# A change to a kernel

A Trainium2 kernel in raw Bass. Each change is traced through the code before it is run; then its result is given, and at the end why.

## The inputs

From the reference program:

~~~python
D_MODEL = 1024
BATCH = 1
SEQ = 512
DEPTH = 2
N_A_LAYERS = DEPTH // 2
N_B_LAYERS = DEPTH - N_A_LAYERS
CONV_WIDTH = 31
N_HEADS = 16
HEAD_DIM = D_MODEL // N_HEADS
D_FF = 4 * D_MODEL
D_PLE = 256
Q_BLOCK = 128
EPS = 1e-6
NEG_BIG = -1e30
DEPTH_2 = 1
LRU_WIDTH = 512
LRU_HEADS = 8
LRU_HEAD_DIM = LRU_WIDTH // LRU_HEADS
LRU_CONV = 4
LRU_C = 8.0
MOBA_HEADS = 8
MOBA_HEAD_DIM = 64
MOBA_WIDTH = MOBA_HEADS * MOBA_HEAD_DIM
MOBA_BLOCK = 256
MOBA_TOPK = 3
MOBA_Q_CHUNK = 16
MEM_LEN = 256
XATTN_HEADS = 4
XATTN_HEAD_DIM = 128
XATTN_WIDTH = XATTN_HEADS * XATTN_HEAD_DIM
N_BRANCH = 3
IN_COLS = 2 * LRU_WIDTH + 3 * MOBA_WIDTH + XATTN_WIDTH + N_BRANCH * D_MODEL
D_FF_2 = 3 * D_MODEL
FFN_CONV = 3
NORM_EPS = 1e-6
_drawn_inputs = setup_inputs
def setup_inputs(seed=0):
    out = dict(first_inputs(seed))
    for name, value in second_inputs(seed + 1).items():
        if name != "x":
            out[name + "_2"] = value
    return out
def setup_inputs(seed=0):
    import zlib
    import numpy as np
    out = dict(_drawn_inputs(seed))
    spreads = {}
    factors = {'mix_norm': 2.74,
     'conv_b_pw1': 5.219,
     'conv_b_dw': 2.767,
     'conv_ln_b': 5.596,
     'kv_norm': 4.45,
     'ple_norm': 8.0,
     'mix_norm_gain_2': 3.655,
     'lru_b_a_2': 29.157,
     'lru_b_x_2': 8.0,
     'mem_norm_gain_2': 8.0,
     'ffn_norm_gain_2': 10.471,
     'ffn_conv_b_2': 29.439,
     'final_norm_gain_2': 22.872,
     'lru_conv_b_2': 3.156}
    for name, (base, spread) in spreads.items():
        noise = np.random.default_rng([zlib.crc32(name.encode()), seed]).standard_normal(out[name].shape)
        drawn = base * np.exp(spread * noise) if base else spread * noise
        out[name] = __import__('jax').numpy.asarray(drawn.astype(out[name].dtype))
    for name, factor in factors.items():
        out[name] = (out[name] * factor).astype(out[name].dtype)
    return out
~~~

## The kernel

This version passes the check below. Parts that the changes do not touch are left out, as marked.

~~~python
from contextlib import ExitStack
import concourse.bass as bass
from concourse import mybir
F32 = mybir.dt.float32
F32R = mybir.dt.float32r
BF16 = mybir.dt.bfloat16
ALU = mybir.AluOpType
ACT = mybir.ActivationFunctionType
AX = mybir.AxisListType
P = 128
S = 512
D = 1024
KB = D // P
# ... lines 14 to 19 stand in the diff
NEG = -1e30
ATANH = [1.0 / (2 * k + 1) for k in range(1, 9)]
PARAM_BLOCKS = [
    ("mix0", 8), ("mix1", 8), ("b_a1", 8), ("b_g1", 8), ("w_dw", 8 * TAPS), ("b_dw", 8), ("ln_g", 8), ("ln_b", 8),
    ("b_pw2", 8), ("kv", 8), ("ffn0", 8), ("ffn1", 8), ("ple0", 8), ("ple1", 8), ("final1", 8),
    ("mix2", 8), ("lru_w", 16), ("lru_b", 4), ("lru_ba", 4), ("lru_bx", 4), ("lam", 4), ("memg", 8),
    ("ffn2", 8), ("cw", 24 * 3), ("cb", 24), ("final2", 8), ("slope", 8), ("b_f", 1),
]
COL, _n = {}, 0
for _name, _k in PARAM_BLOCKS:
    COL[_name] = _n
    _n += _k
NPARAM = _n
class Pos:
    def __init__(self, const, step=0, i=0):
        self.const, self.step, self.i = const, step, i
    def at(self, d=0):
        return self.const + d + self.step * self.i
    def slot(self, ring, d=0):
        return (self.const + d) % ring
    def turns(self, ring, d=0):
        assert self.step % ring == 0
        return (self.const + d) // ring + (self.step // ring) * self.i
    def plus(self, d):
        return Pos(self.const + d, self.step, self.i)
# ... lines 45 to 49 left out
        self.count[name] = base + n
        return base
def build(nc, hbm, out, upto=None):
    led = Ledger()
    def phase(slabs=0, blks=0, **more):
        at = {"slab": led.take("slab", slabs), "blk": led.take("blk", blks)}
# ... lines 56 to 64 stand in the diff
    ffn, proj, gate = [None, None], [None, None], [None, None]
    def plan_ffn(l):
        ffn[l] = phase(slabs=32, blks=64, full=32, split=40, sq=8, acc=7, norm=1, stat=1)
        proj[l] = phase(slabs=1, blks=8)
        gate[l] = phase(slabs=4, blks=8, sg=8, gm=8, hg=8, split=8 if l == 0 else 0, sq=8, acc=7, norm=1, stat=1)
    plan_ffn(0)
    kvsplit = phase(split=8)
    gq = phase(slabs=4, blks=8)
    gk = phase(slabs=4, blks=8)
    gv = phase(slabs=4, blks=16)
    fox = phase(split=8, step=64, unit=8)
    wo = phase(slabs=4, blks=8, split=8, sq=8, acc=7, norm=1, stat=1)
    p_split[1] = phase(split=1)
# ... lines 78 to 95 left out
    with ExitStack() as ctx:
        def sb(name, shape, dt=F32, where=ctx):
            return where.enter_context(nc.sbuf_tensor(name, shape, dt))
        def sem(name):
            return ctx.enter_context(nc.semaphore(name))
        with ExitStack() as early:
            b_hi = sb("b_hi", [P, KB, S], F32R, early)
            b_lo = sb("b_lo", [P, KB, S], F32R, early)
# ... lines 104 to 106 left out
        A, B = (a_hi, a_lo), (b_hi, b_lo)
# ... lines 108 to 110 left out
        par = sb("par", [P, NPARAM])
        inv_d = sb("inv_d", [P, P])
        ident, identb, tri = sb("ident", [P, P]), sb("identb", [P, P], BF16), sb("tri", [P, P], BF16)
        T = sb("T", [P, 4, S])
        U = sb("U", [P, 2, S])
        acc_sq, sqb = sb("acc_sq", [P, S]), sb("sqb", [P, 2, S])
        rstd, var = sb("rstd", [P, S]), sb("var", [P, S])
        mkv = sb("mkv", [P, 4 * S])
        mk = mkv[:, 0:4 * MEM].rearrange("p (c s) -> p c s", c=4)
        mv = mkv[:, 4 * MEM:].rearrange("p (t n) -> p t n", t=2)
        rcol, colv = sb("rcol", [P, QB]), sb("colv", [P, QB])
        nmax, rsum, rinv = sb("nmax", [P, 2]), sb("rsum", [P, 4]), sb("rinv", [P, 4])
        sp = sb("sp", [P, 8, 4])
# ... lines 124 to 129 stand in the diff
            v_s, qT = sb("v_s", [P, QB, D], F32, lb), sb("qT", [P, KB, S], F32, lb)
            with ExitStack() as lb1:
                wf = sb("wf", [P, KB, 16], F32, lb1)
                wf_hi, wf_lo = sb("wf_hi", [P, KB, P], F32R, lb1), sb("wf_lo", [P, KB, P], F32R, lb1)
            fbias = sb("fbias", [P, 2, S], F32, lb)
        with ExitStack() as lf:
            big1 = sb("big1", [P, KB, S], F32, lf)
            p_raw1 = sb("p_raw1", [P, 2, S], F32, lf)
            p_hi1, p_lo1 = sb("p_hi1", [P, 2, S], F32R, lf), sb("p_lo1", [P, 2, S], F32R, lf)
        with ExitStack() as lc:
            merged = sb("merged", [P, KB, S], F32, lc)
            with ExitStack() as c1:
                qx = sb("qx", [P, 4, S], F32, c1)
            with ExitStack() as c2:
                xap = sb("xap", [P, 4, S + 3], F32, c2)
                ga = sb("ga", [P, 4, S], F32, c2)
                xc = sb("xc", [P, 4, S], F32, c2)
                wga, wgx = sb("wga", [P, 4, P], F32, c2), sb("wgx", [P, 4, P], F32, c2)
            with ExitStack() as c3:
                qm, vm = sb("qm", [P, 4, S], F32, c3), sb("vm", [P, QB, HALF], F32, c3)
                mbias = sb("mbias", [P, 2, 7 * P], F32, c3)
                dist = sb("dist", [P, 7 * P], F32, c3)
        with ExitStack() as ld:
            gpad = sb("gpad", [P, 2, S + 2], F32, ld)
        km = mkv[:, :].rearrange("p (c s) -> p c s", c=4)
        bigs, p_raw, p_hi, p_lo = (big, big1), (p_raw0, p_raw1), (p_hi0, p_hi1), (p_lo0, p_lo1)
        prob, probT = T[:, 0:2, :], T[:, 2:4, :]
# ... lines 157 to 162 stand in the diff
        raw_ready = [sem(f"raw_ready{i}") for i in range(2)]
        w_hi_done, w_lo_done = sem("w_hi_done"), sem("w_lo_done")
        blk_done = sem("blk_done")
        evac = [sem(f"evacuated{i}") for i in range(4)]
        hi_done, lo_done = sem("hi_done"), sem("lo_done")
        x_ready = [sem(f"x_ready{i}") for i in range(4)]
        par_ready, mem_ready = sem("par_ready"), sem("mem_ready")
        p_ready, wf_ready, wg_ready = sem("p_ready"), sem("wf_ready"), sem("wg_ready")
        const_ready, wf_zero, wg_zero, pad_zero = sem("const_ready"), sem("wf_zero"), sem("wg_zero"), sem("pad_zero")
        sq_done, acc_done, stat_done, var_done, rstd_done = (
            sem("sq_done"), sem("acc_done"), sem("stat_done"), sem("var_done"), sem("rstd_done"))
        eps_done = sem("eps_done")
        col_stat, col_eps, col_var, col_done = sem("col_stat"), sem("col_eps"), sem("col_var"), sem("col_done")
# ... lines 176 to 181 stand in the diff
        mean_done, centred, csq_done, cvar_done, normed = (
            sem("mean_done"), sem("centred"), sem("csq_done"), sem("cvar_done"), sem("normed"))
        gm_done, hg_done, fin_done = sem("gated"), sem("h_gated"), sem("fin_done")
        f_stat, f_v, f_exp, f_stored, f_chain = (
            sem("f_stat"), sem("f_v"), sem("f_exp"), sem("f_stored"), sem("f_chain"))
        wf_split, wf_hi_done, silu_done = sem("wf_split"), sem("wf_hi_done"), sem("silu_done")
        qk_copied, bias_ready = sem("qk_copied"), [sem(f"bias_ready{i}") for i in range(2)]
        scored, biased, exped, transposed, pt_copied, pv_done, o_done, ot_done, sum_inv = (
            sem("scored"), sem("biased"), sem("exped"), sem("transposed"), sem("pt_copied"), sem("pv_done"),
            sem("o_done"), sem("ot_done"), sem("sum_inv"))
        xa_c, l_gate, l_act, l_chain, l_u, l_y = (
            sem("xa_conv"), sem("lru_gate_mm"), sem("lru_act"), sem("lru_chain"), sem("lru_u"), sem("lru_y"))
        step_open = sem("step_open")
        sp_e, sp_chain = sem("sp_exp"), sem("sp_chain")
        g_chain, gelu_done = sem("g_chain"), sem("gelu_done")
        dist_ready, mb_ready = sem("dist_ready"), sem("mb_ready")
        out_ready, stored = sem("out_ready"), sem("stored")
        def col(name, k, n=1):
            return par[:, COL[name] + k:COL[name] + k + n]
        def f32(ap):
            return ap.bitcast(F32)
        block = ctx.enter_context(nc.Block())
        @block.sync
        def _(sp_e_):
            q = sp_e_
            def slab(pos, first):
                s = pos.slot(2)
                if not first:
                    q.wait_ge(w_lo_done, pos.at(-1))
                q.dma_start(raw[:, s], hbm["w"][pos.at()] if isinstance(pos.at(), int)
                            else hbm["w"][bass.ds(pos.at(), 1)].rearrange("a p n -> p (a n)")
                            ).then_inc(raw_ready[s], 16)
            def slabs(a, b):
                while a < 2:
                    slab(Pos(a), True)
                    a += 1
                if (b - a) % 2:
                    slab(Pos(a), False)
                    a += 1
                if b > a:
                    with q.Fori(0, (b - a) // 2) as i:
                        slab(Pos(a, 2, i), False)
                        slab(Pos(a + 1, 2, i), False)
            q.dma_start(par[:], hbm["par"]).then_inc(par_ready, 16)
            for c in range(4):
# ... lines 227 to 234 stand in the diff
            q.dma_start(wf[:], hbm["wf"]).then_inc(wf_ready, 16)
            slabs(gk["slab"], gv["slab"] + 2)
            q.wait_ge(f_v, 3)
            q.dma_start(negc_hbm, T[0:16, 3]).then_inc(f_stored, 16)
            q.wait_ge(f_stored, 16)
            def fox_bias(j, hh, first):
# ... lines 241 to 243 left out
            def negc_row(r):
                src = negc_hbm[bass.ds(r, 1), :] if not isinstance(r, int) else negc_hbm[r:r + 1, :]
# ... lines 246 to 252 left out
            q.wait_ge(lo_done, fox["split"] + 8)
            q.dma_start(p_raw1[:], hbm["p"][1]).then_inc(p_ready, 16)
            slabs(wo["slab"] + 2, gxg["slab"])
            for t, name in ((wga, "w_a"), (wgx, "w_x")):
                q.wait_ge(wg_zero, 2)
                for hh in range(2):
                    q.dma_start(t[64 * hh:64 * hh + 64, :, 64 * hh:64 * hh + 64],
                                hbm[name][:, hh].rearrange("j i o -> i j o")).then_inc(wg_ready, 16)
# ... lines 261 to 267 left out
        def _(g):
# ... lines 269 to 271 left out
            g.memset(inv_d[:], 1.0 / D).then_inc(const_ready, 1)
            g.memset(upad[:, :, 0:TAPS - 1], 0.0).then_inc(pad_zero, 1)
# ... lines 274 to 279 left out
            def slab(pos):
                s = pos.slot(2)
                g.wait_ge(w_hi_done, pos.at(1))
                g.tensor_tensor(w_lo[:, s], raw[:, s], f32(w_hi[:, s]), ALU.subtract).then_inc(w_lo_done, 1)
            def slabs(a, b):
                if (b - a) % 2:
                    slab(Pos(a))
                    a += 1
                if b > a:
                    with g.Fori(0, (b - a) // 2) as i:
                        slab(Pos(a, 2, i))
                        slab(Pos(a + 1, 2, i))
            def copies(q_of, k_of, at, n, base, slabs_before):
# ... lines 293 to 301 left out
                        g.tensor_copy(qs[lo:hi, :], q_of(lo, hi, j)).then_inc(qk_copied, 1)
                        g.wait_ge(qk_copied, base + 4 * j + 2 * hh + 1)
                        g.tensor_copy(ks[lo:hi, :], k_of(lo, hi, j)).then_inc(qk_copied, 1)
                one(0, True)
                with g.Fori(1, n) as j:
                    one(j, False)
# ... lines 308 to 318 stand in the diff
            g.wait_ge(lo_done, xat["split"] + 4)
            g.memset(wga[:], 0.0).then_inc(wg_zero, 1)
            g.memset(wgx[:], 0.0).then_inc(wg_zero, 1)
            g.memset(xap[:, :, 0:3], 0.0).then_inc(pad_zero, 1)
            slabs(gxg["slab"] + 0, br[1]["slab"] + 1)
            g.wait_ge(lo_done, lru["split"] + 4)
# ... lines 325 to 328 left out
            g.wait_ge(evac[3], last // 4 + 1)
            copies(dyn(qm), dyn(km), mob, 4, 32, br[1]["slab"] + 1)
            slabs(br[1]["slab"] + 1, ffn2["slab"])
            g.wait_ge(lo_done, mrg["split"] + 8)
            g.memset(gpad[:, :, 0:2], 0.0).then_inc(pad_zero, 1)
            slabs(ffn2["slab"], NS)
        def wait_blk(eng, pos, c):
            eng.wait_ge(blk_done, pos.at(c + 1))
        def wait_evac(eng, pos, c):
            eng.wait_ge(evac[pos.slot(4, c)], pos.turns(4, c) + 1)
        @block.tensor
        def _(pe):
            def free_bank(pos, c):
                b = pos.slot(4, c)
                if pos.const + c >= 4:
                    pe.wait_ge(evac[b], pos.turns(4, c))
# ... lines 345 to 349 left out
            def slab_ws(sp_, bp, x, k0=0, kk=8, n=S, ready=None, hook=None):
                s = sp_.slot(2)
                cc = 16 // kk
                pe.wait_ge(w_lo_done, sp_.at(1))
                for c in range(cc):
                    b = free_bank(bp, c)
                    for k in range(kk):
                        if ready is not None and c == 0:
                            pe.wait_ge(lo_done, ready.at(k + 1))
# ... lines 359 to 364 left out
            def slab_xs(sp_, bp, x, tiles):
                s = sp_.slot(2)
                pe.wait_ge(w_lo_done, sp_.at(1))
                for t in range(tiles):
                    b = free_bank(bp, t)
                    for k in range(8):
                        xh, xl = x[0][:, k, t * P:t * P + P], x[1][:, k, t * P:t * P + P]
                        wh, wl = w_hi[:, s, k * 256:k * 256 + 256], w_lo[:, s, k * 256:k * 256 + 256]
                        m = three(gp[:, b, 0:256], xh, xl, wh, wl, k == 0, k == 7)
                    m.then_inc(blk_done, 1)
            def gemm(at, x, n_slabs=4, hook=None, ready=None, off=0, boff=None, **kw):
# ... lines 376 to 382 left out
                if n_slabs > a:
# ... lines 384 to 386 left out
                    else:
                        with pe.Fori(0, (n_slabs - a) // 2) as i:
                            for s in range(2):
                                slab_ws(Pos(at["slab"] + off + a + s, 2, i), Pos(at["blk"] + boff + 2 * (a + s), 4, i), x, **kw)
            def stat(at, src_ready):
                pe.wait_ge(acc_done, src_ready)
                pe.matmul(ms[:, 0, :], inv_d[:], acc_sq[:], start=True, stop=True).then_inc(stat_done, 1)
            def col_stats():
                for t in range(QB):
                    m = pe.matmul(ms[:, 1, t:t + 1], acc_sq[:, t * P:t * P + P], inv_d[:, 0:1],
# ... lines 397 to 427 stand in the diff
                src = pw2 if l == 0 else wo
                gemm(f, X, ready=src["split"], hook=lambda: stat(f, src["acc"] + 7))
                with pe.Fori(0, 3) as i:
                    for s in range(8):
                        down = s < 4
                        slab_ws(Pos(f["slab"] + 4 + s, 8, i), Pos(f["blk"] + 8 + 2 * s, 16, i),
# ... lines 434 to 440 stand in the diff
            def kv_stats():
                stat(gq, gate[0]["acc"] + 7)
                col_stats()
            gemm(gq, B, ready=gate[0]["split"], hook=kv_stats)
            pe.wait_ge(lo_done, kvsplit["split"] + 8)
            pe.wait_ge(wf_split, 1)
            for k in range(8):
                m = three(ms[:, 2, :], wf_hi[:, k], wf_lo[:, k], a_hi[:, k], a_lo[:, k], k == 0, k == 7)
            m.then_inc(f_stat, 1)
            gemm(gk, A)
            with pe.Fori(0, 2) as i:
                for s in range(2):
                    slab_xs(Pos(gv["slab"] + s, 2, i), Pos(gv["blk"] + 4 * s, 8, i), A, 4)
            def attention(at, n, s_read, n_of, scores, v_of, vw, before_unit, looped):
# ... lines 455 to 476 left out
                def O_(pos, j, up):
                    pe.wait_ge(o_done, pos.at(per))
                    if not isinstance(j, int) or j > 0:
                        pe.wait_ge(lo_done, up)
# ... lines 481 to 509 left out
                pe.wait_ge(lo_done, at["split"] + n)
# ... lines 511 to 539 left out
            def branch(n, k0, ysplit, kn):
                at = br[n]
                for half in range(2):
# ... lines 543 to 545 left out
                    pe.wait_ge(lo_done, ysplit + kn)
# ... lines 547 to 550 left out
            for j, (at, s) in enumerate(((gqm, 0), (gqm, 1), (gkm, 0), (gkm, 1))):
# ... lines 552 to 554 left out
                pe.matmul(ms[:, 0, :], wga[:, j], xc[:, j], start=True, stop=True).then_inc(l_gate, 1)
                pe.matmul(ms[:, 1, :], wgx[:, j], xc[:, j], start=True, stop=True).then_inc(l_gate, 1)
# ... lines 557 to 566 left out
            src = wout
# ... lines 568 to 579 left out
        def _(act):
            def next_w(sp_, bp):
                if not sp_.step and sp_.const + 1 >= NS:
                    return
                s = sp_.slot(2, 1)
                act.wait_ge(raw_ready[s], 16 * (sp_.turns(2, 1) + 1))
                if bp.const > 0:
                    act.wait_ge(blk_done, bp.at())
                act.activation(w_hi[:, s], raw[:, s], ACT.Copy).then_inc(w_hi_done, 1)
            def next_of(at, s, bs=None):
                next_w(Pos(at["slab"] + s), Pos(at["blk"] + (2 * s if bs is None else bs)))
            def square(c, at):
                if c >= 3:
                    act.wait_ge(acc_done, at["acc"] + c - 2)
                dst = acc_sq[:] if c == 0 else sqb[:, c % 2]
                act.activation(dst, h[:, c], ACT.Square).then_inc(sq_done, 1)
            def prep(c, X, gain, at, ready):
                ready()
                square(c, at)
                act.activation(X[0][:, c], h[:, c], ACT.Copy, scale=col(gain, c)).then_inc(hi_done, 1)
            def finish_norm(at):
                act.wait_ge(var_done, at["norm"] + 1)
                act.activation(rstd[:], var[:], ACT.Sqrt).then_inc(rstd_done, 1)
# ... lines 603 to 605 left out
            act.wait_ge(par_ready, 16)
            for c in range(8):
                prep(c, A, "mix0", x0, lambda: act.wait_ge(x_ready[c // 2], 16))
                if c == 1:
                    act.wait_ge(raw_ready[0], 16)
                    act.activation(w_hi[:, 0], raw[:, 0], ACT.Copy).then_inc(w_hi_done, 1)
# ... lines 612 to 658 stand in the diff
                    act.wait_ge(lo_done, ln["split"] + k - 1)
                act.activation(U[:, k % 2], big[:, k], ACT.Silu, bias=col("ln_b", k), scale=col("ln_g", k)).then_inc(silu_done, 1)
                act.wait_ge(silu_done, k + 1)
                act.activation(b_hi[:, k], U[:, k % 2], ACT.Copy).then_inc(hi_done, 1)
            def add_and_prep(at, X, gain, split_at=None, bp0=None):
                for s in range(4):
                    next_of(at, s)
# ... lines 666 to 669 left out
            def up_hi(f, sp_, bp, fu, H_, k):
                next_w(sp_, bp)
                for c in range(2):
                    act.wait_ge(full, fu.at(k + c + 1))
                    act.activation(H_[0][:, k + c], U[:, (k + c) % 2], ACT.Copy).then_inc(hi_done, 1)
            def ffn_layer(l, X, H_):
                f = ffn[l]
                fu = f["full"]
                for s in range(4):
                    sp_, bp = Pos(f["slab"] + s), Pos(f["blk"] + 2 * s)
                    if s == 0:
                        next_w(sp_, bp)
                        finish_norm(pw2 if l == 0 else wo)
                        for c in range(2):
                            act.wait_ge(full, fu + c + 1)
                            act.activation(H_[0][:, c], U[:, c % 2], ACT.Copy).then_inc(hi_done, 1)
# ... lines 686 to 698 left out
                for c in range(8):
                    bp = Pos(proj[l]["blk"])
                    wait_blk(act, bp, c)
                    act.activation(bigs[l][:, c], gp[:, bp.slot(4, c)], ACT.Copy).then_inc(evac[bp.slot(4, c)], 1)
                g = gate[l]
                for c in range(9):
                    if c < 8:
# ... lines 706 to 710 left out
                        act.activation(T[:, c % 2], T[:, c % 2], ACT.Sigmoid).then_inc(sg_done, 1)
# ... lines 712 to 719 left out
            for s in range(4):
# ... lines 721 to 724 left out
                for k in range(3 * s, min(3 * s + 3, 8)):
                    act.activation(a_hi[:, k], h[:, k], ACT.Copy, scale=col("kv", k)).then_inc(hi_done, 1)
                if s == 2:
                    act.wait_ge(wf_ready, 16)
                    act.wait_ge(wf_zero, 2)
                    act.activation(wf_hi[:, :, 0:16], wf[:], ACT.Copy).then_inc(wf_hi_done, 1)
# ... lines 731 to 737 left out
            def attention(at, X, k0, n, per, looped, exp, pt_w, boundary=None):
# ... lines 739 to 750 left out
                def H_(j):
                    act.wait_ge(ot_done, at["unit"] + j + 1)
                    dst = X[0][:, k0 + j] if isinstance(j, int) else X[0][:, bass.ds(k0 + j, 1)].rearrange("p a s -> p (a s)")
# ... lines 754 to 775 left out
            def head_exp(s):
                w = (s % 4 + 1) * P
                return act.activation(prob[:, s % 2, 0:w], prob[:, s % 2, 0:w], ACT.Exp, scale=-1.0,
                                      bias=nmax[:, s % 2:s % 2 + 1], accum_out=rsum[:, s % 4:s % 4 + 1])
# ... lines 780 to 795 left out
            def x_exp(s):
                return act.activation(prob[:, s % 2, 0:MEM], ms[:, s % 2, 0:MEM], ACT.Exp,
                                      bias=nmax[:, s % 2:s % 2 + 1], accum_out=rsum[:, s % 4:s % 4 + 1])
# ... lines 799 to 851 left out
            for k in range(8):
                act.wait_ge(gm_done, br[1]["gm"] + 8 if k == 0 else br[1]["gm"] + 8)
                act.activation(a_hi[:, k], merged[:, k], ACT.Copy).then_inc(hi_done, 1)
            add_and_prep(wout, B, "ffn2")
            f = ffn2
            def gu(sp_, bp, gl, fu, k):
# ... lines 858 to 863 left out
                bias = col("cb", k) if not gl.step else par[:, bass.ds(COL["cb"] + 8 + k + 8 * i, 1)]
                act.activation(T[:, k % 2], T[:, k % 2], ACT.Gelu_apprx_tanh, bias=bias).then_inc(gelu_done, 1)
                act.wait_ge(full, fu.at(k + 1))
                act.activation(a_hi[:, k], U[:, k % 2], ACT.Copy).then_inc(hi_done, 1)
# ... lines 868 to 882 left out
        def _(v):
            def tt(o, a, b, op):
                return v.tensor_tensor(o, a, b, op)
            def stt(o, a, s, b, op0, op1):
                return v.scalar_tensor_tensor(o, a, s, b, op0, op1)
            def low(at, n, o, full_ap, hi):
                v.wait_ge(hi_done, at + n + 1)
                tt(o, full_ap, f32(hi), ALU.subtract).then_inc(lo_done, 1)
            def low_h(at, k, X, gain):
                v.wait_ge(hi_done, at["split"] + (k if at is not None else 0) + 1)
                stt(X[1][:, k], h[:, k], col(gain, k), f32(X[0][:, k]), ALU.mult, ALU.subtract).then_inc(lo_done, 1)
            def add_square(at, k):
# ... lines 895 to 897 left out
                if k >= 2:
                    v.wait_ge(acc_done, at["acc"] + k - 1)
                tt(acc_sq[:], acc_sq[:], sqb[:, k % 2], ALU.add).then_inc(acc_done, 1)
            def prep(at, k, X, gain, soff=0):
                v.wait_ge(hi_done, at["split"] + soff + k + 1)
                stt(X[1][:, k], h[:, k], col(gain, k), f32(X[0][:, k]), ALU.mult, ALU.subtract).then_inc(lo_done, 1)
                add_square(at, k)
            def finish_var(at):
                v.wait_ge(eps_done, at["norm"] + 1)
                v.reciprocal(var[:], var[:]).then_inc(var_done, 1)
            def norm(at):
                v.wait_ge(stat_done, at["stat"] + 1)
                if at["norm"]:
                    v.wait_ge(rstd_done, at["norm"])
                v.tensor_scalar(var[:], ms[:, 0], EPS, None, ALU.add).then_inc(eps_done, 1)
                finish_var(at)
            def norm_col(n):
                v.wait_ge(col_stat, n + 1)
                v.tensor_scalar(colv[:], ms[:, 1, 0:QB], EPS, None, ALU.add).then_inc(col_eps, 1)
                v.wait_ge(col_eps, n + 1)
                v.reciprocal(colv[:], colv[:]).then_inc(col_var, 1)
            def scaled(o, bp, c, rows=P):
                wait_blk(v, bp, c)
                b = bp.slot(4, c)
                tt(o, gp[:, b], rstd[:], ALU.mult).then_inc(evac[b], 1)
            v.wait_ge(par_ready, 16)
# ... lines 924 to 943 stand in the diff
                for s in range(2):
                    v.wait_ge(sg_done, u0.at(s + 1))
# ... lines 946 to 965 stand in the diff
            for k in range(8):
                tt(big[:, k], big[:, k], ms[:, 1], ALU.subtract).then_inc(centred, 1)
            v.wait_ge(cvar_done, 8)
            v.tensor_scalar(var[:], ms[:, 2], EPS, None, ALU.add).then_inc(eps_done, 1)
            finish_var(ln)
            v.wait_ge(rstd_done, ln["norm"] + 1)
            for k in range(9):
                if k < 8:
                    tt(big[:, k], big[:, k], rstd[:], ALU.mult).then_inc(normed, 1)
                if k >= 1:
                    low(ln["split"], k - 1, b_lo[:, k - 1], U[:, (k - 1) % 2], b_hi[:, k - 1])
            for k in range(9):
                if k < 8:
                    bp = Pos(pw2["blk"])
                    wait_blk(v, bp, k)
                    stt(h[:, k], gp[:, bp.slot(4, k)], col("b_pw2", k), h[:, k], ALU.add, ALU.add).then_inc(evac[bp.slot(4, k)], 1)
                if k >= 1:
                    prep(pw2, k - 1, A, "ffn0")
            def up_block(bp, c, fu, spl, H_, k):
                scaled(T[:, k % 4], bp, c)
                wait_evac(v, bp, c)
                stt(U[:, k % 2], T[:, k % 4], 0.0, T[:, k % 4], ALU.max, ALU.mult).then_inc(full, 1)
                if k >= 1:
                    low_hid(spl, H_, k - 1)
            def low_hid(spl, H_, k):
                v.wait_ge(hi_done, spl.at(k + 1))
                tt(H_[1][:, k], U[:, k % 2], f32(H_[0][:, k]), ALU.subtract).then_inc(lo_done, 1)
            def add_h(bp, k):
                wait_blk(v, bp, k)
                b = bp.slot(4, k)
                tt(h[:, k], gp[:, b], h[:, k], ALU.add).then_inc(evac[b], 1)
            def ffn_layer(l, X, H_):
# ... lines 998 to 1020 left out
                for c in range(9):
                    if c < 7:
                        scaled(T[:, (c + 1) % 2], bp, c + 1)
                    if c < 8:
                        v.wait_ge(sg_done, g["sg"] + c + 1)
                        tt(T[:, 2 + c % 2], T[:, c % 2], bigs[l][:, c], ALU.mult).then_inc(gm_done, 1)
                        v.wait_ge(gm_done, g["gm"] + c + 1)
                        tt(h[:, c], h[:, c], T[:, 2 + c % 2], ALU.add).then_inc(hg_done, 1)
# ... lines 1029 to 1135 left out
            def head_bias(b_of, ready):
                def bias(j, s):
# ... lines 1138 to 1210 left out
            for j in range(4):
                scaled(ga[:, j], Pos(gxg["blk"] + 4), j)
                for t in range(4):
                    src = xap[:, j, t:t + S]
# ... lines 1215 to 1302 left out
            for k in range(8):
                stt(h[:, k], h[:, k], col("final2", k), rstd[:], ALU.mult, ALU.mult).then_inc(out_ready, 1)
# ... lines 1305 to 1308 left out
def _slabs(i):
    import numpy as np
    out = []
    def plain(w, c0=0, c1=None, rows=8):
        per = 16 // rows
        c1 = w.shape[1] if c1 is None else c1
        for c in range(c0, c1, per * P):
            out.append(_tiles(w, rows, [c + P * n for n in range(per)]))
    def pairs(w0, w1, cols0, cols1):
        for a, b in zip(cols0, cols1):
            out.append(np.concatenate([w0[:, a:a + P], w1[:, b:b + P]], axis=1)
                       .reshape(8, P, 2 * P).transpose(1, 0, 2).reshape(P, SLAB))
    pw1 = i["conv_w_pw1"][0]
    pairs(pw1, pw1, range(0, D, P), range(D, 2 * D, P))
    plain(i["w_mem_kv_2"][0])
    plain(i["conv_w_pw2"][0])
    def ffn(l):
        for c in range(4):
            plain(i["ffn_w1"][l], c * D, (c + 1) * D)
            plain(i["ffn_w2"][l][c * D:(c + 1) * D])
        plain(i["ple_w_proj"][l], rows=2)
        plain(i["ple_w_gate"][l])
    ffn(0)
    plain(i["attn_w_q"][0])
    plain(i["w_kvf"], 0, 2 * D)
    plain(i["attn_w_o"][0])
    ffn(1)
    w = i["w_in_2"][0]
    plain(w, 5 * HALF, 6 * HALF)
    def branch(n):
        for half in range(2):
            c = 6 * HALF + n * D + half * HALF
            plain(w, c, c + HALF)
            plain(i["w_branch_2"][0, n], half * HALF, (half + 1) * HALF, rows=4)
    branch(2)
    plain(w, 0, 2 * HALF)
    plain(w, 2 * HALF, 5 * HALF)
    branch(0)
    branch(1)
    plain(i["w_out_2"][0])
    for c in range(3):
        pairs(i["w_ffn_gate_2"][0], i["w_ffn_up_2"][0], range(c * D, (c + 1) * D, P), range(c * D, (c + 1) * D, P))
        plain(i["w_ffn_down_2"][0][c * D:(c + 1) * D])
    return np.stack(out)
def _params(i):
    import numpy as np
    def cols(*vs):
        return np.concatenate([np.asarray(v).reshape(-1, P).T for v in vs], axis=1)
    b1 = i["conv_b_pw1"][0]
    slope = np.broadcast_to((2.0 ** -np.arange(1.0, 9.0)).astype(np.float32), (P, 8))
    b_f = np.zeros((P, 1), np.float32)
    b_f[0:16, 0] = i["b_f"]
    parts = {
        "mix0": cols(i["mix_norm"][0]), "mix1": cols(i["mix_norm"][1]), "b_a1": cols(b1[:D]), "b_g1": cols(b1[D:]),
        "w_dw": cols(*i["conv_w_dw"][0]), "b_dw": cols(i["conv_b_dw"][0]), "ln_g": cols(i["conv_ln_g"][0]),
        "ln_b": cols(i["conv_ln_b"][0]), "b_pw2": cols(i["conv_b_pw2"][0]), "kv": cols(i["kv_norm"]),
        "ffn0": cols(i["ffn_norm"][0]), "ffn1": cols(i["ffn_norm"][1]), "ple0": cols(i["ple_norm"][0]),
        "ple1": cols(i["ple_norm"][1]), "final1": cols(i["final_norm"]), "mix2": cols(i["mix_norm_gain_2"][0]),
        "lru_w": cols(*i["lru_conv_w_2"][0]), "lru_b": cols(i["lru_conv_b_2"][0]),
        "lru_ba": cols(i["lru_b_a_2"][0].reshape(-1)), "lru_bx": cols(i["lru_b_x_2"][0].reshape(-1)),
        "lam": cols(i["lru_lambda_2"][0]), "memg": cols(i["mem_norm_gain_2"][0]), "ffn2": cols(i["ffn_norm_gain_2"][0]),
        "cw": cols(*i["ffn_conv_w_2"][0]), "cb": cols(i["ffn_conv_b_2"][0]), "final2": cols(i["final_norm_gain_2"]),
        "slope": slope, "b_f": b_f,
    }
    return np.concatenate([parts[n] for n, _ in PARAM_BLOCKS], axis=1)
def _major(a):
    return a.reshape(a.shape[0], -1, P).transpose(2, 1, 0)
def kernel(**inputs):
    import numpy as np
    import concourse.bacc as bacc
# ... lines 1379 to 1385 stand in the diff
    }
    arrays = {k: np.ascontiguousarray(a) for k, a in arrays.items()}
    nc = bacc.Bacc("TRN2", target_bir_lowering=False, num_devices=1)
    hbm = {k: nc.dram_tensor(k + "_hbm", a.shape, mybir.dt.from_np(a.dtype), kind="ExternalInput").ap()
           for k, a in arrays.items()}
    out = nc.dram_tensor("out_hbm", (P, KB, S), F32, kind="ExternalOutput").ap()
    build(nc, hbm, out)
    r = run_bass_kernel_spmd(nc, [{k + "_hbm": a for k, a in arrays.items()}], core_ids=[0])
    got = r.results[0]["out_hbm"]
    return np.ascontiguousarray(got.transpose(2, 1, 0).reshape(1, S, D))
~~~

## The check

Each version is built for the chip and then run in the instruction-level simulator with its race detector on. The run must end, and the outputs must be finite and agree with the reference within bounds. A version can fail by a data race, a semaphore race, a deadlock, NaN or inf, wrong values, a read of memory that it has not written, or a refusal by the build. The simulator fills memory that was never written with NaN and refuses most reads of bytes that still belong to an earlier tile.

## Change 1, to the kernel above

~~~diff
--- before.py
+++ after.py
@@ -14,6 +14,7 @@
 QB = S // P
 SLAB = 16 * P
 TAPS = 31
+POOL_TAPS = 10
 EPS = 1e-6
 MEM = 256
 HALF = 512
@@ -56,9 +57,8 @@
         at.update({k: led.take(k, n) for k, n in more.items()})
         return at
     x0 = phase(split=8, sq=8, acc=7, norm=1, stat=1)
-    memp = phase(split=1)
-    p_split = [phase(split=1), None]
-    pw1 = phase(slabs=8, blks=16, sg=8, conv=2 * TAPS * 4)
+    p_split = [None, None]
+    pw1 = phase(slabs=8, blks=16, sg=8)
     memkv = phase(slabs=4, blks=8)
     ln = phase(split=8, norm=1)
     pw2 = phase(slabs=4, blks=8, split=8, sq=8, acc=7, norm=1, stat=1)
@@ -124,6 +124,8 @@
         with ExitStack() as la:
             big = sb("big", [P, KB, S], F32, la)
             upad = sb("upad", [P, 2, S + TAPS - 1], F32, la)
+            pool_sum = sb("pool_sum", [P, 2, S], F32, la)
+            mem_raw = sb("mem_raw", [P, KB, MEM], F32, la)
             p_raw0 = sb("p_raw0", [P, 2, S], F32, la)
             p_hi0, p_lo0 = sb("p_hi0", [P, 2, S], F32R, la), sb("p_lo0", [P, 2, S], F32R, la)
         with ExitStack() as lb:
@@ -157,6 +159,8 @@
         o_sb = U[:, 0, :].rearrange("p (t n) -> p t n", t=QB)
         qs, ks = sqb[:, 0, :], sqb[:, 1, :]
         dt_i = mybir.dt.int32
+        mem_sq = big[:, 4:8].rearrange("p a (k s) -> p (a k) s", s=MEM)
+        CONV_OPS = 2 * (TAPS - POOL_TAPS + 1)
         gp = ctx.enter_context(nc.psum_tensor("gp", [P, 4, S], F32))
         ms = ctx.enter_context(nc.psum_tensor("ms", [P, 4, S], F32))
         negc_hbm = nc.dram_tensor("negc_scratch", (16, S), F32, kind="Internal").ap()
@@ -176,6 +180,8 @@
         msq_done, mstat_done, mvar_done, mrstd_done, mscaled = (
             sem("msq_done"), sem("mstat_done"), sem("mvar_done"), sem("mrstd_done"), sem("mscaled"))
         meps_done = sem("meps_done")
+        mp_hi, mp_lo = sem("mem_p_hi"), sem("mem_p_lo")
+        tap_done, pool_conv = sem("tap_product"), sem("pool_conv")
         full = sem("full")
         sg_done = sem("sigmoid_done")
         u_done, conv_done = sem("u_done"), sem("conv_done")
@@ -227,8 +233,8 @@
                 q.dma_start(h[:, 2 * c:2 * c + 2], hbm["x"][:, 2 * c:2 * c + 2]).then_inc(x_ready[c], 16)
                 if c == 0:
                     slab(Pos(0), True)
-            q.dma_start(T[:].rearrange("p a b -> p (a b)"), hbm["mem"]).then_inc(mem_ready, 16)
             slab(Pos(1), True)
+            q.dma_start(mem_raw[:], hbm["mem"]).then_inc(mem_ready, 16)
             q.dma_start(p_raw0[:], hbm["p"][0]).then_inc(p_ready, 16)
             slabs(2, gk["slab"])
             q.wait_ge(hg_done, gate[0]["hg"] + 8)
@@ -308,11 +314,28 @@
                 g.wait_ge(qk_copied, base + 4 * n)
             def dyn(t):
                 return lambda lo, hi, j: t[lo:hi, j, :] if isinstance(j, int) else t[lo:hi, bass.ds(j, 1), :].rearrange("p a s -> p (a s)")
-            slabs(0, gk["slab"] - 4)
+            def add_taps(i):
+                for t in range(1, POOL_TAPS):
+                    for s in range(2):
+                        g.wait_ge(tap_done, 2 * POOL_TAPS * i + 2 * t + s + 1)
+                        if t >= 2:
+                            g.wait_ge(pool_conv, 2 * (POOL_TAPS - 1) * i + 2 * t + s - 3)
+                        g.tensor_tensor(pool_sum[:, s], pool_sum[:, s], sqb[:, s], ALU.add).then_inc(pool_conv, 1)
+            slabs(0, 4)
+            add_taps(0)
+            g.wait_ge(mp_hi, 1)
+            g.tensor_tensor(b_lo[:, :, 0:MEM], mem_raw[:], f32(b_hi[:, :, 0:MEM]), ALU.subtract).then_inc(mp_lo, 1)
+            g.wait_ge(mp_hi, 2)
+            g.tensor_tensor(p_lo0[:], p_raw0[:], f32(p_hi0[:]), ALU.subtract).then_inc(mp_lo, 1)
+            with g.Fori(1, 4) as i:
+                for s in range(2):
+                    slab(Pos(2 + s, 2, i))
+                add_taps(i)
+            slabs(10, gq["slab"] + 1)
             g.wait_ge(hg_done, gate[0]["hg"] + 8)
             g.memset(f32(wf_hi[:]), 0.0).then_inc(wf_zero, 1)
             g.memset(f32(wf_lo[:]), 0.0).then_inc(wf_zero, 1)
-            slabs(gk["slab"] - 4, wo["slab"] + 1)
+            slabs(gq["slab"] + 1, wo["slab"] + 1)
             g.wait_ge(f_stored, 16)
             copies(dyn(qT), dyn(kT), fox, 8, 0, wo["slab"] + 1)
             slabs(wo["slab"] + 1, gxg["slab"] + 0)
@@ -397,31 +420,29 @@
                                   start=True, stop=True, skip_group_check=True)
                 m.then_inc(col_stat, 1)
             pe.wait_ge(const_ready, 7)
-            def first_stats():
-                stat(x0, x0["acc"] + 7)
+            def memory_stat():
                 pe.wait_ge(msq_done, 1)
                 for k in range(8):
-                    m = pe.matmul(ms[:, 3, 0:MEM], inv_d[:], big[:].rearrange("p a b -> p (a b)")[:, k * MEM:(k + 1) * MEM],
-                                  start=(k == 0), stop=(k == 7))
+                    m = pe.matmul(ms[:, 1, 0:MEM], inv_d[:], mem_sq[:, k], start=(k == 0), stop=(k == 7))
                 m.then_inc(mstat_done, 1)
             for s in range(2):
                 slab_ws(Pos(s), Pos(2 * s), A, ready=Pos(x0["split"]) if s == 0 else None,
-                        hook=first_stats if s == 0 else None)
+                        hook=memory_stat if s else lambda: stat(x0, x0["acc"] + 7))
             with pe.Fori(0, 3) as i:
                 for s in range(2):
                     slab_ws(Pos(2 + s, 2, i), Pos(4 + 2 * s, 4, i), A)
-            pe.wait_ge(lo_done, memp["split"] + 1)
+            pe.wait_ge(mp_lo, 1)
             for s in range(2):
                 slab_ws(Pos(memkv["slab"] + s), Pos(memkv["blk"] + 2 * s), B, n=MEM)
-            for s in range(2):
-                slab_xs(Pos(memkv["slab"] + 2 + s), Pos(memkv["blk"] + 4 + 2 * s), B, 2)
-            for k in range(8):
-                pe.wait_ge(conv_done, 62 * (k // 2 + 1))
+            for k in range(8):
+                pe.wait_ge(conv_done, CONV_OPS * (k // 2 + 1))
                 m = pe.matmul(ms[:, 1, :], inv_d[:], big[:, k], start=(k == 0), stop=(k == 7))
             m.then_inc(mean_done, 1)
+            slab_xs(Pos(memkv["slab"] + 2), Pos(memkv["blk"] + 4), B, 2)
             for k in range(8):
                 pe.wait_ge(csq_done, k + 1)
                 pe.matmul(ms[:, 2, :], inv_d[:], sqb[:, k % 2], start=(k == 0), stop=(k == 7)).then_inc(cvar_done, 1)
+            slab_xs(Pos(memkv["slab"] + 3), Pos(memkv["blk"] + 6), B, 2)
             gemm(pw2, B, ready=ln["split"])
             def ffn_layer(l, X, H_):
                 f = ffn[l]
@@ -434,7 +455,10 @@
                                 H_ if down else X, ready=Pos(f["split"], 8, i) if s == 0 else None)
                 for s in range(4):
                     slab_ws(Pos(f["slab"] + 28 + s), Pos(f["blk"] + 56 + 2 * s), H_, ready=Pos(f["split"] + 24) if s == 0 else None)
-                pe.wait_ge(lo_done, p_split[l]["split"] + 1)
+                if l == 0:
+                    pe.wait_ge(mp_lo, 2)
+                else:
+                    pe.wait_ge(lo_done, p_split[l]["split"] + 1)
                 slab_ws(Pos(proj[l]["slab"]), Pos(proj[l]["blk"]), (p_hi[l], p_lo[l]), kk=2)
                 gemm(gate[l], X, ready=f["split"] + 32, hook=lambda: stat(gate[l], f["acc"] + 7))
             ffn_layer(0, A, B)
@@ -612,47 +636,62 @@
             next_w(Pos(0), Pos(0))
             finish_norm(x0)
             act.wait_ge(mem_ready, 16)
-            bigf, Tf = big[:].rearrange("p a b -> p (a b)"), T[:].rearrange("p a b -> p (a b)")
-            act.activation(bigf[:, 0:8 * MEM], Tf, ACT.Square).then_inc(msq_done, 1)
+            act.activation(mem_sq, mem_raw[:], ACT.Square).then_inc(msq_done, 1)
+            def pw1_gates(bp, pcol):
+                for s in range(2):
+                    wait_evac(act, bp, 2 * s + 1)
+                    act.activation(T[:, 2 * s + 1], T[:, 2 * s + 1], ACT.Sigmoid, bias=pcol("b_g1", s, 0)).then_inc(sg_done, 1)
+            def tap_products(i, pcol):
+                for t in range(POOL_TAPS):
+                    for s in range(2):
+                        src = upad[:, s, t:t + S]
+                        if t == 0:
+                            act.wait_ge(u_done, 2 * i + s + 1)
+                            m = act.activation(pool_sum[:, s], src, ACT.Identity, scale=pcol("w_dw", s, 0), bias=pcol("b_dw", s, 0))
+                        else:
+                            if t >= 2:
+                                act.wait_ge(pool_conv, 2 * (POOL_TAPS - 1) * i + 2 * t + s - 3)
+                            m = act.activation(sqb[:, s], src, ACT.Copy, scale=pcol("w_dw", s, 8 * t))
+                        m.then_inc(tap_done, 1)
+            def col0(n, s, o):
+                return col(n, o + s)
+            next_w(Pos(1), Pos(2))
+            pw1_gates(Pos(0), col0)
+            next_w(Pos(2), Pos(4))
+            tap_products(0, col0)
+            next_w(Pos(3), Pos(6))
             act.wait_ge(mvar_done, 1)
             act.activation(U[:, 0, 0:MEM], var[:, 0:MEM], ACT.Sqrt).then_inc(mrstd_done, 1)
             act.wait_ge(mscaled, 8)
-            act.activation(b_hi[:, :, 0:MEM], Tf.rearrange("p (k s) -> p k s", k=8), ACT.Copy).then_inc(hi_done, 1)
+            act.activation(b_hi[:, :, 0:MEM], mem_raw[:], ACT.Copy).then_inc(mp_hi, 1)
             act.wait_ge(p_ready, 16)
-            act.activation(p_hi0[:], p_raw0[:], ACT.Copy).then_inc(hi_done, 1)
-            def pw1_gate(s, sp_, bp, n, skip=False):
-                if not skip:
-                    next_w(sp_, bp)
-                wait_evac(act, bp, 1)
-                act.activation(T[:, 2 * s + 1], T[:, 2 * s + 1], ACT.Sigmoid,
-                               bias=col("b_g1", n)).then_inc(sg_done, 1)
-            for s in range(2):
-                pw1_gate(s, Pos(s), Pos(2 * s), s, skip=(s == 0))
-            with act.Fori(0, 3) as i:
-                for s in range(2):
-                    sp_, bp = Pos(2 + s, 2, i), Pos(4 + 2 * s, 4, i)
-                    next_w(sp_, bp)
-                    wait_evac(act, bp, 1)
-                    act.activation(T[:, 2 * s + 1], T[:, 2 * s + 1], ACT.Sigmoid,
-                                   bias=par[:, bass.ds(COL["b_g1"] + 2 + s + 2 * i, 1)]).then_inc(sg_done, 1)
-            for s in range(2):
-                next_of(memkv, s)
-                for c in range(2):
-                    bp = Pos(memkv["blk"] + 2 * s)
-                    wait_blk(act, bp, c)
-                    act.activation(mk[:, 2 * s + c, :], gp[:, bp.slot(4, c), 0:MEM], ACT.Copy).then_inc(evac[bp.slot(4, c)], 1)
-            for s in range(2):
-                next_of(memkv, 2 + s)
+            act.activation(p_hi0[:], p_raw0[:], ACT.Copy).then_inc(mp_hi, 1)
+            with act.Fori(1, 4) as i:
+                def coli(n, s, o):
+                    return par[:, bass.ds(COL[n] + o + s + 2 * i, 1)]
+                pw1_gates(Pos(0, 4, i), coli)
+                next_w(Pos(2, 2, i), Pos(4, 4, i))
+                tap_products(i, coli)
+                next_w(Pos(3, 2, i), Pos(6, 4, i))
+            for c in range(4):
+                bp = Pos(memkv["blk"])
+                wait_blk(act, bp, c)
+                act.activation(mk[:, c, :], gp[:, bp.slot(4, c), 0:MEM], ACT.Copy).then_inc(evac[bp.slot(4, c)], 1)
+            def memory_values(s):
                 for t in range(2):
                     bp = Pos(memkv["blk"] + 4 + 2 * s)
                     wait_blk(act, bp, t)
                     act.activation(mv[:, t, 256 * s:256 * s + 256], gp[:, bp.slot(4, t), 0:256], ACT.Copy).then_inc(evac[bp.slot(4, t)], 1)
+            next_of(memkv, 2)
             for k in range(8):
                 act.wait_ge(centred, k + 1)
                 if k >= 2:
                     act.wait_ge(cvar_done, k - 1)
                 act.activation(sqb[:, k % 2], big[:, k], ACT.Square).then_inc(csq_done, 1)
+            memory_values(0)
+            next_of(memkv, 3)
             finish_norm(ln)
+            memory_values(1)
             for k in range(8):
                 act.wait_ge(normed, k + 1)
                 if k >= 2:
@@ -924,20 +963,9 @@
             for k in range(8):
                 prep(x0, k, A, "mix0")
             norm(x0)
-            v.wait_ge(mstat_done, 1)
             v.wait_ge(rstd_done, 1)
-            v.tensor_scalar(var[:, 0:MEM], ms[:, 3, 0:MEM], EPS, None, ALU.add).then_inc(meps_done, 1)
-            v.wait_ge(meps_done, 1)
-            v.reciprocal(var[:, 0:MEM], var[:, 0:MEM]).then_inc(mvar_done, 1)
-            v.wait_ge(mrstd_done, 1)
-            Tk = T[:].rearrange("p a b -> p (a b)").rearrange("p (k s) -> p k s", k=8)
-            for k in range(8):
-                stt(Tk[:, k], Tk[:, k], col("memg", k), U[:, 0, 0:MEM], ALU.mult, ALU.mult).then_inc(mscaled, 1)
-            low(memp["split"], 0, b_lo[:, :, 0:MEM], Tk, b_hi[:, :, 0:MEM])
-            low(p_split[0]["split"], 0, p_lo0[:], p_raw0[:], p_hi0[:])
             v.wait_ge(pad_zero, 1)
-            v.wait_ge(lo_done, memp["split"] + 1)
-            def pw1_pair(bp, u0, cv, pcol, dst):
+            def pw1_pair(bp, u0, cv, pc, pcol, dst, mem_norm=False):
                 for s in range(2):
                     scaled(T[:, 2 * s], bp, 2 * s)
                     scaled(T[:, 2 * s + 1], bp, 2 * s + 1)
@@ -946,20 +974,36 @@
                     wait_evac(v, bp, 2 * s)
                     if cv.step:
                         v.wait_ge(conv_done, cv.at())
+                        v.wait_ge(tap_done, 2 * POOL_TAPS * (cv.i + 1))
                     stt(upad[:, s, TAPS - 1:], T[:, 2 * s], pcol("b_a1", s, 0), T[:, 2 * s + 1], ALU.add, ALU.mult).then_inc(u_done, 1)
-                for t in range(TAPS):
+                for n in range(TAPS - POOL_TAPS):
                     for s in range(2):
-                        src, o = upad[:, s, t:t + S], dst(s)
-                        if t == 0:
+                        t = POOL_TAPS + n
+                        src, sum_ = upad[:, s, t:t + S], ms[:, 3 * s]
+                        if n == 0:
                             v.wait_ge(u_done, u0.at(s + 1))
-                            m = v.tensor_scalar(o, src, pcol("w_dw", s, 0), pcol("b_dw", s, 0), ALU.mult, ALU.add)
+                            m = v.tensor_scalar(sum_, src, pcol("w_dw", s, 8 * t), None, ALU.mult)
                         else:
-                            v.wait_ge(conv_done, cv.at(2 * t + s - 1))
-                            m = stt(o, src, pcol("w_dw", s, 8 * t), o, ALU.mult, ALU.add)
+                            v.wait_ge(conv_done, cv.at(2 * n + s - 1))
+                            m = stt(sum_, src, pcol("w_dw", s, 8 * t), sum_, ALU.mult, ALU.add)
                         m.then_inc(conv_done, 1)
-            pw1_pair(Pos(0), Pos(0), Pos(0), lambda n, s, o: col(n, o + s), lambda s: big[:, s])
+                        if mem_norm and n == 2 and s == 0:
+                            v.wait_ge(mstat_done, 1)
+                            v.tensor_scalar(var[:, 0:MEM], ms[:, 1, 0:MEM], EPS, None, ALU.add).then_inc(meps_done, 1)
+                        if mem_norm and n == 4 and s == 0:
+                            v.wait_ge(meps_done, 1)
+                            v.reciprocal(var[:, 0:MEM], var[:, 0:MEM]).then_inc(mvar_done, 1)
+                for s in range(2):
+                    v.wait_ge(conv_done, cv.at(CONV_OPS - 3 + s))
+                    v.wait_ge(pool_conv, pc.at(2 * POOL_TAPS - 3 + s))
+                    tt(dst(s), ms[:, 3 * s], pool_sum[:, s], ALU.add).then_inc(conv_done, 1)
+            pw1_pair(Pos(0), Pos(0), Pos(0), Pos(0), lambda n, s, o: col(n, o + s), lambda s: big[:, s],
+                     mem_norm=True)
+            v.wait_ge(mrstd_done, 1)
+            for k in range(8):
+                stt(mem_raw[:, k], mem_raw[:, k], col("memg", k), U[:, 0, 0:MEM], ALU.mult, ALU.mult).then_inc(mscaled, 1)
             with v.Fori(0, 3) as i:
-                pw1_pair(Pos(4, 4, i), Pos(2, 2, i), Pos(2 * TAPS, 2 * TAPS, i),
+                pw1_pair(Pos(4, 4, i), Pos(2, 2, i), Pos(CONV_OPS, CONV_OPS, i), Pos(2 * POOL_TAPS - 2, 2 * POOL_TAPS - 2, i),
                          lambda n, s, o: par[:, bass.ds(COL[n] + o + 2 + s + 2 * i, 1)],
                          lambda s: big[:, bass.ds(2 + s + 2 * i, 1)].rearrange("p a s -> p (a s)"))
             v.wait_ge(mean_done, 1)
@@ -1379,7 +1423,7 @@
     from concourse.bass_utils import run_bass_kernel_spmd
     i = {k: np.asarray(v) for k, v in inputs.items()}
     arrays = {
-        "w": _slabs(i), "par": _params(i), "x": _major(i["x"][0]), "mem": _major(i["mem_2"][0]).reshape(P, -1),
+        "w": _slabs(i), "par": _params(i), "x": _major(i["x"][0]), "mem": _major(i["mem_2"][0]),
         "p": np.stack([_major(i["p"][l, 0]) for l in range(2)]),
         "wf": i["w_kvf"][:, 2 * D:].reshape(KB, P, 16).transpose(1, 0, 2),
         "w_a": i["lru_w_a_2"][0].reshape(4, 2, 64, 64), "w_x": i["lru_w_x_2"][0].reshape(4, 2, 64, 64),
~~~

### Trace

1. Hunks in order.
 - `POOL_TAPS = 10` is new.
 - `memp`, `p_split[0]` and the unused `conv` count leave the ledger.
 - `pool_sum` and `mem_raw` join scope `la`; `mem_sq` aliases `big[:, 4:8]`; `CONV_OPS` is 44.
 - Semaphores `mp_hi`, `mp_lo`, `tap_done` and `pool_conv` are added.
 - The memory DMA goes to `mem_raw`, after slab 1.
 - GpSimd gets `add_taps`, both low-part subtractions and new slab ranges.
 - TensorE moves the memory statistic to `ms[:, 1]` and spreads the two `slab_xs`.
 - ScalarE gets `tap_products` and a new slab order.
 - VectorE sums taps 10..30 in `ms[:, 0]` and `ms[:, 3]`, then adds `pool_sum`.
 - The host `mem` array keeps three dimensions.

2. Space. `la` is now 16384 + 4336 + 4096 + 8192 + 4096 + 8192 = 45296 bytes. `lc` with `c2` is 16384 + 8240 + 8192 + 8192 + 4096 = 45104, so the visible peak grows by 192. The other parts, taking the usual shapes for omitted declarations (`a_hi`, `a_lo`, `h`, `raw`, `w_hi`, `w_lo`), give 131072 + 3652 + 30720 + 200 = 165644, hence 210940. The Trainium skill gives about 208 KiB usable, 212992. About 2 KB remains; omitted lines prevent an exact total.

3. Counts of the VectorE convolution. Per pair there are 21 taps × 2 plus 2 final adds, 44 = `CONV_OPS`. At n=1, s=0 the wait is `cv.at(1)`, the completion of n=0, s=0. The last product for s is number 41+s, and `cv.at(CONV_OPS - 3 + s)` is 41+s. TensorE waits 44, 88, 132, 176 for pairs 0..3. These agree.

4. Counts of the shared taps. ScalarE increments `tap_done` 20 times per pair; GpSimd increments `pool_conv` 18 times. For t=1, s=0, pair 0 GpSimd waits for 3: the t=0 products are 1 and 2, and this product is 3. At t=2 it waits `pool_conv` 1, the previous add on the same half. The last, t=9, s=1, waits 20 and then 16, which is t=8, s=1. Pair 2 adds 40 and 36. VectorE waits `pc.at(17 + s)`, the adds 17 and 18. Exact throughout.

5. Can ScalarE overwrite a product before GpSimd adds it? For t=2 it waits `pool_conv` 18i+1+s, the add of t=1 that read that `sqb` half. For t=0 and t=1 of pair 1, `u_done` 3 comes from an stt preceded by `v.wait_ge(conv_done, cv.at())` = 44; the final adds in that 44 waited for `pool_conv` 17 and 18. Both `pool_sum` and `sqb` are therefore free. In pair 0 the earlier readers of `sqb` finished before `acc_done` 7, hence before `stat_done`.

6. `upad` now has a second reader. Before pair i+1 is written, VectorE waits `2 * POOL_TAPS * (cv.i + 1)`: 20, 40, 60 for loop trips 0, 1, 2. That covers every product of the previous pair. The left padding is covered by `pad_zero`, which VectorE waits for before any `u_done`.

7. PSUM banks and operands. `ms[:, 0]` was written by `stat(x0)` and read in `norm`, whose `eps_done` is awaited before the sums begin. `ms[:, 3]` loses its old memory statistic. Memory uses `ms[:, 1]`; the mean writes that bank only after `conv_done` 44, and VectorE waited `meps_done` at n=4, so the read has finished. Variance uses bank 2. Each VectorE instruction has one PSUM tensor input, the limit the Trainium skill's PSUM page sets, and writes fp32. GpSimd handles SBUF only.

8. Slab order on ScalarE, possible cycle? It loads slab 1, then 2 at `blk_done` 2, gates pair 0, loads 3 at 4, and makes products. GpSimd's `slabs(0, 4)` needs high parts through slab 3, all issued before the products that need its adds. Slab 4 follows at 6. In trip i=1 the gates read blocks 5 and 7 (`evac` 2), slab 5 waits `blk_done` 8, products run, and slab 6 waits 10. GpSimd runs slabs 4 and 5, then adds. Trip 3 loads slab 9 at 16 and 10 at 18. Ready counts fit: slab 5 is the third in slot 1, wait 48. No cycle appears.

9. Does the memory path hold up the first pair? The square is issued before the gates, and `memory_stat` needs only it. VectorE computes reciprocal variance inside pair 0; ScalarE takes the root after its products, while VectorE waits `mrstd_done` only after pair 0. Then 8 `mscaled` admit the `b_hi` copy, and `mp_hi` 1 admits GpSimd's subtraction. GpSimd has finished `add_taps(0)` by then, and slab 8 waits `mp_lo` 1. `mp_hi` 2 and `mp_lo` 2 cover the p split.

10. Storage of memory data. `mem_sq` has shape [128, 8, 256], matching `mem_raw` and the host array. Its area `big[:, 4:8]` is next written by pair 2, after VectorE's `mstat_done` wait. In-place scaling of `mem_raw` also follows that wait, so the square has read it. `var` is rewritten only after `rstd_done` 1; the later LayerNorm write follows `mrstd_done`.

11. Memory projections. `mk` copies blocks 16..19, freeing four banks. Slab 10 was loaded in trip 3; slab 11 waits `blk_done` 20, slab 12 waits 22. TensorE's mean precedes `slab_xs` 10, while variance precedes `slab_xs` 11. ScalarE finishes the squares before `memory_values(0)`, so TensorE gets each `csq_done`. `memory_values(1)` waits for the last memory block before `b_hi` is reused.

12. Ledger and later slabs. `hi_done` and `lo_done` lose the two increments as well as the two ledger entries; layer 1 keeps its branch. GpSimd runs slabs 10..53 and then, past the `hg_done` wait, 54..65. Slab 53 is the first of `gq`; its high part belongs to the last gate slab's `next_w`, by the one-ahead pattern. The call itself is in omitted lines. GpSimd's wait for `hg_done` still precedes the `wf` memsets, so the shifted `p_raw0`/`p_hi0`/`p_lo0` addresses cannot be overwritten early by them.

13. The riskiest new access is reuse of `upad` and `pool_sum` across three engines. `v.wait_ge(tap_done, 2 * POOL_TAPS * (cv.i + 1))` closes the first, and the `conv_done`/`u_done` chain closes the second. The narrow space margin and omitted slab lines leave some doubt. The forecast is a pass.

Verdict before the run: it passes the check (chance of passing: 84 in 100).

### Result

The version passed the check.

## Why change 1 passed

A near version failed with a data race:

~~~text
RaceCondition: Single-core race (core 0)
WRITE(b_hi) without proper synchronization with prior op READ(b_hi) which is PE instruction #555, but this WRITE is only synchronized with PE instructions through #553.
Prior Instruction I-1141 :  PE Matmult out=[dt.float32@gp_set+1024:[[2048, 128], [1, 256]]] in=[dt.float32r@w_lo_set+2048:[[4096, 128], [1, 256]], dt.float32r@b_hi_set:[[4096, 128], [1, 128]]] start_tensor_calc=False stop_tensor_calc=False tile_size=(128, 128) tile_position=(0, 0) 
[cut]
~~~

From that version to this one:

~~~diff
--- before.py
+++ after.py
@@ -692,7 +692,6 @@
             next_of(memkv, 3)
             finish_norm(ln)
-            for k in range(8):
-                if k == 2:
-                    memory_values(1)
+            memory_values(1)
+            for k in range(8):
                 act.wait_ge(normed, k + 1)
                 if k >= 2:
~~~

The change moves the second memory-value product late: `slab_xs(Pos(memkv["slab"] + 3), Pos(memkv["blk"] + 6), B, 2)` now runs after the variance matmuls and still reads `b_hi` as its stationary operand. ScalarE next overwrites that buffer with `act.activation(b_hi[:, k], U[:, k % 2], ACT.Copy)`.

`finish_norm(ln)` does not order the two. It depends on the variance matmuls, which TensorE issues before this `slab_xs`. What protects `b_hi` is `memory_values(1)` ahead of the loop: its two `wait_blk` calls require both blocks of that slab, so every read of `b_hi` there has finished before k=0 writes.

The near version called `memory_values(1)` at `k == 2`, so the copies for k=0 and k=1 came before those waits. The message names a WRITE of `b_hi` against PE instruction #555, a matmul with `w_lo` as moving operand, `b_hi` as stationary operand and `gp` as output, ordered only through #553. That is a memory-value matmul of this slab; the exact writing instruction is cut, likely the k=0 copy.

The deciding rule, that a write must be ordered after the earlier read, comes from the message. In the kernel before the change, ScalarE evacuated all memory-value blocks before the squares, hence before these writes.

The trace in hindsight. The forecast was right. Step 11 decided it: `memory_values(1)` "waits for the last memory block before `b_hi` is reused", the line the near version lacked in time. Step 13 ranked `upad` and `pool_sum` as riskiest, while the near run failed on `b_hi`. Step 2 took the shapes of omitted declarations as usual, and step 12 rested partly on the omitted gate call. The pass settles the space doubt for the build and the slab-order doubt in the simulator; it settles nothing for the chip.

When a matmul that reads a buffer is moved after a statistic, check that the next writer of the buffer is ordered after that matmul too, by a wait for it or for a later TensorE matmul, since a wait on the statistic covers only the matmuls issued up to it.
